# A change to a kernel

A Trainium2 kernel in raw Bass. Each change is traced through the code before it is run; then its result is given, and at the end why.

## The inputs

From the reference program:

~~~python
D_MODEL = 1024
BATCH = 1
SEQ = 1024
DEPTH = 1
CHUNK = 64
N_MEM = 256
EPS = 1e-6
GDN_HEADS = 4
GDN_DK = 128
GDN_DV = 128
CONV_K = 4
DSA_HEADS = 8
DSA_HD = 64
IDX_HEADS = 16
IDX_HD = 64
TOPK_MAX = 256
XA_HEADS = 4
XA_HD = 128
D_FF = ((8 * D_MODEL + 3 * 256 - 1) // (3 * 256)) * 256
GDN_KEY_DIM = GDN_HEADS * GDN_DK
GDN_VAL_DIM = GDN_HEADS * GDN_DV
GDN_CONV_CH = 2 * GDN_KEY_DIM + GDN_VAL_DIM
DSA_DIM = DSA_HEADS * DSA_HD
IDX_Q_DIM = IDX_HEADS * IDX_HD
IN_SPLITS = (GDN_CONV_CH, GDN_VAL_DIM, GDN_HEADS, GDN_HEADS,
             DSA_DIM, DSA_DIM, DSA_DIM, IDX_Q_DIM, IDX_HD, IDX_HEADS)
D_IN = GDN_CONV_CH + GDN_VAL_DIM + 2 * GDN_HEADS + 3 * DSA_DIM + IDX_Q_DIM + IDX_HD + IDX_HEADS
D_MIX = GDN_VAL_DIM + DSA_DIM
XA_DIM = XA_HEADS * XA_HD
kernel_name = "hybrid_gdn_dsa_memxattn_block"
_drawn_inputs = setup_inputs
def setup_inputs(seed: int = 0) -> dict:
    key = jax.random.key(seed)
    ks = jax.random.split(key, 24)
    f32 = jnp.float32
    def dense(k, fan_in, fan_out):
        return jax.random.normal(k, (DEPTH, fan_in, fan_out), f32) * fan_in ** -0.5
    def gain(k, n):
        return 1.0 + 0.02 * jax.random.normal(k, (DEPTH, n), f32)
    x = jax.random.normal(ks[0], (BATCH, SEQ, D_MODEL), f32)
    mem = jax.random.normal(ks[1], (BATCH, N_MEM, D_MODEL), f32)
    dt = jnp.exp(jax.random.uniform(ks[6], (DEPTH, GDN_HEADS), f32, np.log(1e-3), np.log(1e-1)))
    return {
        "x": x,
        "mem": mem,
        "g_mix": gain(ks[2], D_MODEL),
        "w_in": dense(ks[3], D_MODEL, D_IN),
        "conv_w": jax.random.normal(ks[4], (DEPTH, CONV_K, GDN_CONV_CH), f32) * CONV_K ** -0.5,
        "a_log": jnp.log(jax.random.uniform(ks[5], (DEPTH, GDN_HEADS), f32, 1.0, 16.0)),
        "dt_bias": dt + jnp.log(-jnp.expm1(-dt)),
        "g_gdn_out": gain(ks[7], GDN_DV),
        "g_q_dsa": gain(ks[8], DSA_HD),
        "g_k_dsa": gain(ks[9], DSA_HD),
        "w_out": dense(ks[10], D_MIX, D_MODEL),
        "g_xattn": gain(ks[11], D_MODEL),
        "g_mem": gain(ks[12], D_MODEL),
        "w_xq": dense(ks[13], D_MODEL, XA_DIM),
        "w_xkv": dense(ks[14], D_MODEL, 2 * XA_DIM),
        "g_xq": gain(ks[15], XA_HD),
        "g_xk": gain(ks[16], XA_HD),
        "w_xo": dense(ks[17], XA_DIM, D_MODEL),
        "g_ffn": gain(ks[18], D_MODEL),
        "w_gu": dense(ks[19], D_MODEL, 2 * D_FF),
        "w_down": dense(ks[20], D_FF, D_MODEL),
    }
def setup_inputs(seed=0):
    import zlib
    import numpy as np
    out = dict(_drawn_inputs(seed))
    spreads = {}
    factors = {'g_gdn_out': 6.555,
     'g_q_dsa': 8.0,
     'g_k_dsa': 8.0,
     'g_xattn': 8.0,
     'g_mem': 8.0,
     'g_xq': 8.0,
     'g_xk': 8.0,
     'g_ffn': 4.264}
    for name, (base, spread) in spreads.items():
        noise = np.random.default_rng([zlib.crc32(name.encode()), seed]).standard_normal(out[name].shape)
        drawn = base * np.exp(spread * noise) if base else spread * noise
        out[name] = __import__('jax').numpy.asarray(drawn.astype(out[name].dtype))
    for name, factor in factors.items():
        out[name] = (out[name] * factor).astype(out[name].dtype)
    return out
~~~

## The kernel

This version passes the check below. Parts that the changes do not touch are left out, as marked.

~~~python
from contextlib import ExitStack
import concourse.bass as bass
from concourse import mybir
F32 = mybir.dt.float32
F32R = mybir.dt.float32r
ALU = mybir.AluOpType
ACT = mybir.ActivationFunctionType
AX = mybir.AxisListType.X
P = 128
SEQ, D, N_MEM = 1024, 1024, 256
CHUNK = 64
KT = D // P
TT = SEQ // P
BANK = 512
HALVES = SEQ // BANK
EPS = 1e-6
GH, GD = 4, 128
SH, SD = 8, 64
# ... lines 19 to 31 left out
RING = 3
class Steps:
    def __init__(self, sem, names):
        self.sem, self.names, self.n = sem, list(names), 0
        self.at = {x: i + 1 for i, x in enumerate(self.names)}
    def value(self, name, rnd=0):
        return rnd * len(self.names) + self.at[name]
    def mark(self, ins, name, rnd=0):
        self.n += 1
        assert self.n == self.value(name, rnd), (name, rnd, self.n)
        ins.then_inc(self.sem, 1)
        return ins
    def wait(self, eng, name, rnd=0):
        eng.wait_ge(self.sem, self.value(name, rnd))
def chunks(n):
    return [(c, min(BANK, n - c)) for c in range(0, n, BANK)]
def build_layer(nc, x, mem, g_mix, w_in, conv_w, a_log, dt_bias, g_gdn_out, g_q_dsa, g_k_dsa, w_out,
                g_xattn, g_mem, w_xq, w_xkv, g_xq, g_xk, w_xo, g_ffn, w_gu, w_down, out):
    ctx = ExitStack()
    with ctx:
        base = (nc.sbuf_base + 63) // 64 * 64
        def at(name, shape, kb, dt=F32):
            return nc.alloc_sbuf_tensor_at(name, shape, dt, offset=base + int(kb * KB))
        def sem(name):
            return ctx.enter_context(nc.semaphore(name))
        def steps(name, names):
# ... lines 58 to 63 stand in the diff
            t = at(name, [P, cols], cur[0])
            cur[0] += (cols * 4 + 31) // 32 * 32 / KB
            return t
        ident = small("ident", P)
# ... lines 68 to 74 left out
        gB = small("gB", D)
        half_ones = small("half_ones", 2 * P)
        blk2 = small("blk2", 2)
        ones1 = small("ones1", 2)
        zero1 = small("zero1", 2)
        eps_t = small("eps_t", 2)
        wba = small("wba", TT * 24)
        top8 = small("top8", 16)
        ss = small("ss", 128)
        sd = small("sd", 128)
        rs = small("rs", 128)
# ... lines 86 to 97 left out
        WR = at("WR", [P, RING, 1024], 20)
        WS = at("WS", [P, RING, 2, 1024], 32, F32R)
        HS = at("HS", [P, 2, KT, SEQ], 56, F32R)
        X = at("X", [P, TT, D], 120)
        xn = at("xn", [P, 2, D], 152)
        junk = at("junk", [P, 2, D], 160)
# ... lines 104 to 125 left out
        S = at("S", [P, 2, BANK], 116)
# ... lines 127 to 135 left out
        yB = at("yB", [P, 4, SEQ], 152)
        vtok = at("vtok", [P, TT, BANK], 56)
# ... lines 138 to 149 stand in the diff
        PTx = at("PTx", [P, 4, 2, BANK], 104)
        AS = at("AS", [P, 2, 2, SEQ], 168, F32R)
# ... lines 152 to 154 left out
        w_in0, w_out0, w_xq0, w_xkv0, w_xo0, w_gu0, w_dn0 = (
            a[0] for a in (w_in, w_out, w_xq, w_xkv, w_xo, w_gu, w_down))
        def cols_of(w, c, n=P):
            return w[:, bass.ds(c, n)].rearrange("(k p) c -> p k c", p=P)
        units = ["small"]
        units += [cols_of(w_in0, C_IQ + a * P) for a in range(8)]
        N_QKV = len(units)
        units += [cols_of(w_in0, C_QKV + a * P) for a in range(12)]
        N_Z = len(units)
        units += [cols_of(w_in0, C_Z + a * P) for a in range(4)]
        units += [cols_of(w_in0, C_DQ + a * P) for a in range(12)]
# ... lines 166 to 173 stand in the diff
        N_FF = len(units)
        PER = 6
        assert PER % RING == 0
        ups, pairs, freed = {}, {}, []
        for n in range(N_FF):
# ... lines 179 to 185 left out
        landed = [sem(f"w_landed{i}") for i in range(RING)]
# ... lines 187 to 192 left out
        unit_done = sem("unit_done")
        down_out = sem("down_out")
        down_add = sem("down_add")
        up_freed = sem("up_freed")
        consts = sem("consts")
        x_in = [sem(f"x_in{i}") for i in range(4)]
        row_in = sem("row_in")
        gB_in = sem("gB_in")
# ... lines 201 to 208 left out
        def link(key, eng, chain, ins):
            linked[key] += 1
# ... lines 211 to 229 stand in the diff
                    act.wait_ge(m.ss, t - 1)
                act.activation(junk[:, t % 2, :], m.X[:, t, :], ACT.Square,
                               accum_out=ss[:, t:t + 1]).then_inc(m.ss, 1)
                act.wait_ge(m.ss, t + 1)
                act.activation(sd[:, t:t + 1], ss[:, t:t + 1], ACT.Sqrt, bias=eps_t[:, 0:1],
# ... lines 235 to 269 stand in the diff
            if m >= 2:
                pe.wait_ge(up_freed, m - 1)
            for half, (c, w) in enumerate(chunks(width)):
                acc = ps[0:ncol, 2 * (m % 2) + half, 0:w]
                for k in range(KT):
                    hi, lo = (WS[:, n % RING, s, k * ncol:(k + 1) * ncol] for s in (0, 1))
                    pe.matmul(acc, lo, src[:, 0, k, c:c + w], start=(k == 0), stop=False)
                    pe.matmul(acc, hi, src[:, 1, k, c:c + w], start=False, stop=False)
                    mm = pe.matmul(acc, hi, src[:, 0, k, c:c + w], start=False, stop=(k == KT - 1))
                    if between and half * KT + k + 1 < HALVES * KT:
                        between(half * KT + k)
# ... lines 281 to 287 stand in the diff
                        pe.wait_ge(w_split, split - 1 + s)
                        ready(s)
                    for q in range(4):
                        t, h = (4 * r + q) // 2, q % 2
                        if s == 0 and (r or blk is not None):
                            pe.wait_ge(down_add, (0 if blk is None else blk) + 4 * r + q - 3)
                        whi, wlo = (WS[:, slots[s], a, h * BANK:(h + 1) * BANK] for a in (0, 1))
                        xhi, xlo = lhs(s, t)
                        acc = ps[:, 4 + q, :]
                        pe.matmul(acc, xlo, whi, start=(s == 0), stop=False)
                        pe.matmul(acc, xhi, wlo, start=False, stop=False)
# ... lines 299 to 305 stand in the diff
                if not first:
# ... lines 307 to 312 stand in the diff
        qi_lo = sem("qi_lo")
        dots_out, relu_out, acc_out = sem("dots_out"), sem("relu_out"), sem("score_acc")
# ... lines 315 to 321 left out
        topk = sem("topk")
# ... lines 323 to 333 stand in the diff
                    + ["sd", "ed", "erem", "last"])
        g0d = steps("g0_dve", ["z", "max", "sp", "g", "rs", "rq", "nbed"] + [f"n{e}" for e in range(16)])
        gp = steps("gdn_pe", ["k0", "k1", "v0", "v1", "GQ", "diff", "db0", "db1", "x0"]
# ... lines 337 to 359 left out
            ptc.append(ptc[-1] + len(chunks((t + 1) * P)))
# ... lines 361 to 367 stand in the diff
        x0a = steps("xq_act", [f"sq{u}" for u in range(4)] + ["sd"])
        x0d = steps("xq_dve", ["rs"] + [f"n{e}" for e in range(8)])
# ... lines 370 to 373 left out
        def bc(ap, shape):
            return ap.to_broadcast(shape)
# ... lines 376 to 401 left out
        def _(sp):
            def load(n, view=None, split_at=None):
                if n >= RING:
                    sp.wait_ge(w_split, n + 1 - RING)
                slot = n % RING
                if n == 0:
                    for c, w, d in ((C_IK, 80, 0), (C_B, 8, 80)):
                        sp.dma_start(WR[:, 0, 0:KT * N_SMALL].rearrange("p (k c) -> p k c", c=N_SMALL)[:, :, d:d + w],
                                     cols_of(w_in0, c, w)).then_inc(landed[0], 16)
                elif N_OUT <= n < N_KV or n >= N_XO:
                    sp.dma_start(WR[:, slot, :], units[n]).then_inc(landed[slot], 16)
# ... lines 413 to 430 stand in the diff
            back = d_dram.rearrange("(i u) p c -> i p u c", u=4)
            sp.dma_start(vraw[:, :, :], back[2]).then_inc(qk_in[2], 16)
            gp.wait(sp, "w1", 3)
            sp.dma_start(kD[:, :, :], back[1]).then_inc(qk_in[1], 16)
# ... lines 435 to 454 stand in the diff
                    slot = (N_FF + j) % RING
                    sp.wait_ge(w_split, g * PER + (N_FF + j + 1 - RING))
                    if j < 4:
                        c = g * 256 + (j // 2) * P + (j % 2) * D_FF
                        sp.dma_start(WR[:, slot, :].rearrange("p (k c) -> p k c", c=P),
                                     cols_of(w_gu0, c)).then_inc(landed[slot], 16)
                    else:
                        sp.dma_start(WR[:, slot, :], w_dn0[bass.ds(g * 256 + (j - 4) * P, P), :]).then_inc(landed[slot], 16)
            for t in range(TT):
                sp.wait_ge(down_add, 16 * (PAIRS_FF + FFG - 1) + 2 * t + 2)
                sp.dma_start(out[0, t * P:(t + 1) * P, :], X[:, t, :]).then_inc(out_sem, 16)
            sp.wait_ge(out_sem, 16 * TT)
        @block.gpsimd
        def _(pool):
# ... lines 469 to 484 left out
            def split(n_split, slot, land, free, cols):
# ... lines 486 to 488 left out
                hi, lo, w = WS[:, slot, 0, 0:cols], WS[:, slot, 1, 0:cols], WR[:, slot, 0:cols]
# ... lines 490 to 492 left out
            def split_of(n):
                free = None
                if n >= RING:
                    kind, count = freed[n - RING]
# ... lines 497 to 508 left out
            for r in (0, CHUNK):
# ... lines 510 to 512 left out
                for s in range(6):
                    w = 1 << s
                    lev = Lev[rows, s * CHUNK:(s + 1) * CHUNK].rearrange("p (b c) -> p b c", c=2 * w)[:, :, 0:w]
                    nb = CHUNK // (2 * w)
# ... lines 517 to 591 left out
        gO, gQ, gK, gXQ, gXK = (cols_t[:, c:c + 1] for c in (48, 53, 50, 54, 52))
# ... lines 593 to 598 left out
            return c // 4, slice(r0, r0 + CHUNK), r0, 4 * ((c % 4) // 2)
# ... lines 600 to 609 stand in the diff
            mm.then_inc(wba_tr, 1)
            pe.wait_ge(row_in, 16 * 10)
            pe.transpose(ps[:, 5, 0:53], stage[0:53, :], ident[0:53, 0:53]).then_inc(cols_ev, 1)
# ... lines 613 to 618 stand in the diff
                    e = a * PER_A + i
# ... lines 620 to 646 left out
            for e in range(16):
# ... lines 648 to 650 left out
                for q in range(4):
                    col = u * TT + half * 4 + q
# ... lines 653 to 662 left out
            def prep(b, part):
# ... lines 664 to 689 left out
                elif part == "decay":
                    ga.wait(pe, "gQ", b)
                    for j in range(2):
                        for q in range(4):
                            col = 8 * b + 4 * j + q
# ... lines 695 to 847 left out
                    out_tr(heads[i][0] - 1)
# ... lines 849 to 886 stand in the diff
                for t in range(TT):
                    mm = pe.matmul(ps[:, 4, u * TT + t:u * TT + t + 1], sqx[:, u, t * P:(t + 1) * P],
                                   ones1[:, 0:1], start=True, stop=True)
            x0p.mark(mm, "stat")
            x0d.wait(pe, "rs")
            for e in range(8):
# ... lines 893 to 895 left out
                for q in range(4):
                    col = u * TT + half * 4 + q
                    mm = pe.matmul(ps[:, e % 4, q * P:(q + 1) * P], bc(rs[:, col:col + 1], [P, P]), ident[:, :],
# ... lines 899 to 911 stand in the diff
                if t + 1 < TT:
# ... lines 913 to 921 left out
                if t % 4 == 3:
                    g = t // 4
                    pe.wait_ge(xpte, 2 * t + 2)
                    for h in range(4):
                        i = 4 * g + h
# ... lines 927 to 933 stand in the diff
            pe.wait_ge(xolo, 8)
            for p in range(2):
# ... lines 936 to 944 stand in the diff
                    pe.wait_ge(w_split, g * PER + (N_FF + j + 1))
# ... lines 946 to 949 left out
                    for half in range(HALVES):
                        c = slice(half * BANK, (half + 1) * BANK)
                        for k in range(KT):
                            hi, lo = (WS[:, slot, s, k * P:(k + 1) * P] for s in (0, 1))
# ... lines 954 to 956 left out
                    mm.then_inc(unit_done, 1)
# ... lines 958 to 961 left out
        def _(act):
# ... lines 963 to 969 stand in the diff
                act.activation(wT[0:24, c], ps[64:88, half, :], ACT.Copy)
# ... lines 971 to 976 stand in the diff
                    act.wait_ge(dots_out, (a - 1) * PER_A)
# ... lines 978 to 986 left out
            act.activation(wcol(0, IH), w4[:, :, 0:IH], ACT.Copy, scale=IH ** -0.5 * SD ** -0.5).then_inc(wba_ev, 1)
            act.activation(wcol(IH, 8), w4[:, :, IH:24], ACT.Copy).then_inc(wba_ev, 1)
# ... lines 989 to 991 left out
            act.activation(cols_t[:, 54:55], ps[:, 5, 51:52], ACT.Copy, scale=GD ** -0.5).then_inc(cols_sb, 1)
# ... lines 993 to 1001 left out
            def silu_of(u):
# ... lines 1003 to 1008 stand in the diff
                if u >= 2:
                    act.wait_ge(conv_ev, u - 1)
                act.activation(raw[:, u % 2, 3:3 + BANK], up_bank(n, 0), ACT.Copy)
                act.activation(raw[:, u % 2, 3 + BANK:3 + SEQ], up_bank(n, 1), ACT.Copy).then_inc(up_freed, 1)
# ... lines 1013 to 1016 left out
            for v in range(16):
                n = N_Z + v
                act.wait_ge(unit_done, ups[n] + 1)
# ... lines 1020 to 1024 left out
                ins.then_inc(up_freed, 1)
# ... lines 1026 to 1070 left out
            def squares(t):
# ... lines 1072 to 1074 left out
                for h in range(4):
                    ins = act.activation(gB[:, h * P:(h + 1) * P], QKV[:, h, t * P:(t + 1) * P], ACT.Square,
                                         accum_out=ss[:, 4 * t + h:4 * t + h + 1])
                ta.mark(ins, f"q{t}")
            def o_rms(i, t0, t1):
                ta.wait(act, f"q{t1 - 1}")
                ta.mark(act.activation(gtmp[:, 4 * t0:4 * t1], ss[:, 4 * t0:4 * t1], ACT.Sqrt, bias=eps_t[:, 0:1],
                                       scale=1.0 / GD), f"sd{i}")
            def dsa(part, e0, e1):
# ... lines 1084 to 1093 left out
                elif part == "sd":
                    d0p.wait(act, "st15")
                    d0a.mark(act.activation(sd[:, 0:128], ps[:, 7, 0:128], ACT.Sqrt, bias=eps_t[:, 0:1],
                                            scale=1.0 / SD), "sd")
# ... lines 1098 to 1120 left out
            def exp_of(i):
# ... lines 1122 to 1126 left out
                act.activation(L[:, i % 3, 0:n], L[:, i % 3, 0:n], ACT.Exp, bias=sm8[:, i % 4:i % 4 + 1],
                               accum_out=sm8[:, 8 + 8 * (t % 2) + h:9 + 8 * (t % 2) + h]).then_inc(ex, 1)
            def pt_of(i):
# ... lines 1130 to 1132 left out
                for k, (c, w) in enumerate(chunks((t + 1) * P)):
                    act.wait_ge(ptr, ptc[i] + k + 1)
                    act.activation(PT[:, i % 2, c:c + w], ps[:, 4 + (ptc[i] + k) % 2, 0:w], ACT.Copy).then_inc(pte, 1)
            N = len(heads)
            def y_tile(t):
                act.wait_ge(dtr, t + 1)
                act.activation(yB[:, :, t * P:(t + 1) * P], blocks(6 + t % 2), ACT.Copy).then_inc(dyb, 1)
# ... lines 1140 to 1146 left out
            y_tile(TT - 1)
            meet(1, act)
# ... lines 1149 to 1171 stand in the diff
            act.wait_ge(up_freed, ups[N_XO - 1] + 1)
            for u in range(4):
                x0a.mark(act.activation(sqx[:, u, :], qX[:, u, :], ACT.Square), f"sq{u}")
            x0p.wait(act, "stat")
            x0a.mark(act.activation(sd[:, 0:32], ps[:, 4, 0:32], ACT.Sqrt, bias=eps_t[:, 0:1], scale=1.0 / GD), "sd")
            def xprobs(t):
# ... lines 1178 to 1180 left out
                for h in range(4):
                    act.activation(Pb[:, t % 2, h * N_MEM:(h + 1) * N_MEM],
                                   ps[:, 2 * (t % 2) + h // 2, (h % 2) * N_MEM:(h % 2 + 1) * N_MEM], ACT.Exp,
                                   bias=sm8[:, 4 * (t % 2) + h:4 * (t % 2) + h + 1],
                                   accum_out=sm8[:, 8 + 4 * (t % 2) + h:9 + 4 * (t % 2) + h]).then_inc(xex, 1)
            xprobs(0)
            for t in range(TT):
# ... lines 1188 to 1195 left out
                if t % 4 == 3:
                    for h in range(4):
                        i = t - 3 + h
                        act.wait_ge(xo_, i + 1)
                        act.activation(HS[:, 0, h, (t // 4) * BANK:(t // 4 + 1) * BANK], ps[:, 6 + i % 2, :],
                                       ACT.Copy).then_inc(xohi, 1)
# ... lines 1202 to 1204 left out
            with act.Fori(0, FFG) as g:
                for f in range(2):
                    act.wait_ge(unit_done, g * 4 + (UPS_FF + 2 * f + 1))
# ... lines 1208 to 1212 left out
                    for half in range(HALVES):
                        c = slice(half * BANK, (half + 1) * BANK)
                        act.wait_ge(f_prod, g * 4 + (2 * f + half + 2))
                        act.activation(AS[:, f, 0, c], prod[:, c], ACT.Copy).then_inc(f_hi, 1)
        @block.vector
# ... lines 1218 to 1223 stand in the diff
                c = slice(half * BANK, (half + 1) * BANK)
                for r in (0, SD):
                    ins = dve.tensor_tensor(kI[r:r + SD, 1, c], ps[0:SD, half, :], kI[0:SD, 0, c].bitcast(F32),
                                            ALU.subtract)
            ins.then_inc(up_freed, 1)
            def queries_lo(a):
                for half in range(HALVES):
                    c = slice(half * BANK, (half + 1) * BANK)
                    dve.wait_ge(qi_hi, 2 * a + half + 1)
                    for j in range(2):
                        r, o = slice(SD * j, SD * j + SD), slice(SD * (1 - j), SD * (2 - j))
                        ins = dve.tensor_tensor(qI[o, a % 2, j, c], up_bank(a + 1, half)[r, :],
                                                qI[r, a % 2, j, c].bitcast(F32), ALU.subtract)
# ... lines 1237 to 1244 stand in the diff
                acc = score[:, EOFF[t] + c:EOFF[t] + c + w]
                weight = wba[:, t * 24 + 2 * a + j:t * 24 + 2 * a + j + 1]
                dve.wait_ge(relu_out, e + 1)
                if e < PER_J:
                    dve.tensor_scalar(acc, relu[:, e % 3, 0:w], weight, None, ALU.mult).then_inc(acc_out, 1)
# ... lines 1250 to 1292 left out
            g0d.mark(dve.tensor_tensor(gtmp[:, 64:96], gtmp[:, 64:96], gtmp[:, 32:64], ALU.add), "sp")
# ... lines 1294 to 1370 left out
                    sd_.mark(dve.tensor_tensor(new, Sl[:, :], ps[:, 6, :], ALU.add), "S", c)
                else:
                    sd_.mark(dve.tensor_copy(new, ps[:, 6, :]), "S", c)
# ... lines 1374 to 1417 left out
            def out_tile(t):
# ... lines 1419 to 1424 left out
                dve.tensor_tensor(dtok[:, :].rearrange("p (h c) -> p h c", c=SD),
                                  ps[:, 6 + t % 2, :].rearrange("p (h c) -> p h c", c=SD),
                                  bc(sm8[:, 24:32].unsqueeze(2), [P, SH, SD]), ALU.mult).then_inc(dnd, 1)
            for i, (t, h) in enumerate(heads):
# ... lines 1429 to 1438 left out
                dve.tensor_reduce(sm8[:, i % 4:i % 4 + 1], L[:, i % 3, 0:n], AX, ALU.max, negate=True).then_inc(mx, 1)
                if h == 2 and t:
# ... lines 1441 to 1462 stand in the diff
                u, c = e // 2, slice((e % 2) * BANK, (e % 2 + 1) * BANK)
                x0p.wait(dve, f"bc{e}")
                x0d.mark(dve.scalar_tensor_tensor(qX[:, u, c], qX[:, u, c], gXQ, ps[:, e % 4, :],
                                                  ALU.mult, ALU.mult), f"n{e}")
# ... lines 1467 to 1474 left out
            for t in range(TT):
# ... lines 1476 to 1480 left out
                dve.reciprocal(sm8[:, 24:28], sm8[:, 8 + 4 * (t % 2):12 + 4 * (t % 2)]).then_inc(xr, 1)
                dve.wait_ge(xr, t + 1)
                pv = Pb[:, t % 2, :].rearrange("p (h c) -> p h c", c=N_MEM)
                dve.tensor_tensor(pv, pv, bc(sm8[:, 24:28].unsqueeze(2), [P, 4, N_MEM]), ALU.mult).then_inc(xpn, 1)
                if t % 4 == 3:
                    for h in range(4):
                        i = t - 3 + h
                        c = slice((t // 4) * BANK, (t // 4 + 1) * BANK)
                        dve.wait_ge(xohi, i + 1)
# ... lines 1490 to 1497 stand in the diff
                for f in range(2):
                    dve.wait_ge(unit_done, g * 4 + (UPS_FF + 2 * f + 2))
                    dve.wait_ge(f_hi, g * 4 + (2 * f + 1))
                    dve.wait_ge(f_lo, g * 4 + (2 * f + 1))
                    for half in range(HALVES):
                        c = slice(half * BANK, (half + 1) * BANK)
                        dve.wait_ge(f_sil, g * 4 + (2 * f + half + 2))
                        dve.tensor_tensor(prod[:, c], sil[:, c], ps[:, 2 + half, :], ALU.mult).then_inc(f_prod, 1)
                    for half in range(HALVES):
                        c = slice(half * BANK, (half + 1) * BANK)
                        dve.wait_ge(f_hi, g * 4 + (2 * f + half + 2))
                        dve.tensor_tensor(AS[:, f, 1, c], prod[:, c], AS[:, f, 0, c].bitcast(F32),
                                          ALU.subtract).then_inc(f_lo, 1)
# ... lines 1511 to 1527 left out
~~~

## The check

Each version is built for the chip and then run in the instruction-level simulator with its race detector on. The run must end, and the outputs must be finite and agree with the reference within bounds. A version can fail by a data race, a semaphore race, a deadlock, NaN or inf, wrong values, a read of memory that it has not written, or a refusal by the build. The simulator fills memory that was never written with NaN and refuses most reads of bytes that still belong to an earlier tile.

## Change 1, to the kernel above

~~~diff
--- before.py
+++ after.py
@@ -58,6 +58,7 @@
             return Steps(sem(name), names)
         ps = ctx.enter_context(nc.psum_tensor("ps", [P, 8, BANK], F32))
         z_dram = nc.dram_tensor("z_spill", (GH, P, SEQ), F32, kind="Internal").ap()
+        kv_dram = nc.dram_tensor("kv_spill", (P, 2 * 4 * N_MEM), F32, kind="Internal").ap()
         d_dram = nc.dram_tensor("dsa_spill", (12, P, SEQ), F32, kind="Internal").ap()
         cur = [0.0]
         def small(name, cols):
@@ -138,12 +139,15 @@
         L = at("L", [P, 3, SEQ], 72)
         PT = at("PT", [P, 2, SEQ], 84)
         dtok = at("dtok", [P, BANK], 92)
-        M0 = at("M0", [P, 2, D], 186)
-        MS = at("MS", [P, 2, KT, N_MEM], 168, F32R)
-        sqk = at("sqk", [P, 4, N_MEM], 186)
-        kX = at("kX", [P, 4, N_MEM], 194)
-        vX = at("vX", [P, 4, N_MEM], 198)
-        vXt = at("vXt", [P, 2, BANK], 202)
+        KW = at("KW", [P, 2, 1024], 168)
+        M0 = at("M0", [P, 2, D], 176)
+        MT = at("MT", [P, KT, N_MEM], 184)
+        kr = at("kr", [P, 4, N_MEM], 194)
+        vr = at("vr", [P, 4, N_MEM], 198)
+        gM = at("gM", [P, D], 202)
+        sqk = at("sqk", [P, 4, N_MEM], 176)
+        kv0 = at("kv0", [P, 2, 4 * N_MEM], 140)
+        kvX = at("kvX", [P, 2, 4 * N_MEM], 192)
         qX = at("qX", [P, 4, SEQ], 168)
         sqx = at("sqx", [P, 4, SEQ], 56)
         Pb = at("Pb", [P, 2, 4 * N_MEM], 72)
@@ -166,8 +170,6 @@
         N_OUT = len(units)
         units += [w_out0[k * P:(k + 1) * P, :] for k in range(8)]
         N_KV = len(units)
-        units += [cols_of(w_xkv0, a * P) for a in range(8)]
-        N_XQ = len(units)
         units += [cols_of(w_xq0, a * P) for a in range(4)]
         N_XO = len(units)
         units += [w_xo0[k * P:(k + 1) * P, :] for k in range(4)]
@@ -211,19 +213,21 @@
             ins.then_inc(chain, 1)
             eng.wait_ge(chain, linked[key])
         class Norm:
-            def __init__(self, tag, X, n, dst, ready):
-                self.X, self.n, self.dst, self.ready = X, n, dst, ready
+            def __init__(self, tag, X, n, dst, ready, nb=4):
+                self.X, self.n, self.dst, self.ready, self.nb = X, n, dst, ready, nb
                 self.ss, self.sd, self.rs, self.xn, self.tr, self.hi, self.lo = (
                     sem(f"{tag}_{x}") for x in ("ss", "sd", "rs", "xn", "tr", "hi", "lo"))
+            def bank(self, t, j):
+                return 2 * (t % self.nb) + j
         def dst_of(m, part, t, j):
             return m.dst[:, part, 4 * j:4 * j + 4, t * P:(t + 1) * P]
         def blocks(bank):
             return ps[:, bank, :].rearrange("p (k c) -> p k c", c=P)
-        def norm_act(act, m):
+        def norm_act(act, m, after=None):
             def evac(t):
                 for j in range(2):
                     act.wait_ge(m.tr, 2 * t + j + 1)
-                    act.activation(dst_of(m, 0, t, j), blocks(2 * (t % 4) + j), ACT.Copy).then_inc(m.hi, 1)
+                    act.activation(dst_of(m, 0, t, j), blocks(m.bank(t, j)), ACT.Copy).then_inc(m.hi, 1)
             for t in range(m.n):
                 m.ready(act, t)
                 if t >= 2:
@@ -235,35 +239,42 @@
                                scale=1.0 / D).then_inc(m.sd, 1)
                 if t:
                     evac(t - 1)
+                if after:
+                    after(t)
             evac(m.n - 1)
+        def norm_dve_lo(dve, m, t):
+            for j in range(2):
+                dve.wait_ge(m.hi, 2 * t + j + 1)
+                dve.tensor_tensor(dst_of(m, 1, t, j), blocks(m.bank(t, j)),
+                                  dst_of(m, 0, t, j).bitcast(F32), ALU.subtract).then_inc(m.lo, 1)
+        def norm_dve_tile(dve, m, t, g_count):
+            if t == 0:
+                dve.wait_ge(gB_in, 16 * g_count)
+            dve.wait_ge(m.sd, t + 1)
+            dve.reciprocal(rs[:, t:t + 1], sd[:, t:t + 1]).then_inc(m.rs, 1)
+            dve.wait_ge(m.rs, t + 1)
+            if t >= 2:
+                dve.wait_ge(m.tr, 2 * (t - 1))
+            dve.scalar_tensor_tensor(xn[:, t % 2, :], m.X[:, t, :], rs[:, t:t + 1], gB[:, :],
+                                     ALU.mult, ALU.mult).then_inc(m.xn, 1)
+            if t:
+                norm_dve_lo(dve, m, t - 1)
         def norm_dve(dve, m, g_count):
-            def lo(t):
-                for j in range(2):
-                    dve.wait_ge(m.hi, 2 * t + j + 1)
-                    dve.tensor_tensor(dst_of(m, 1, t, j), blocks(2 * (t % 4) + j),
-                                      dst_of(m, 0, t, j).bitcast(F32), ALU.subtract).then_inc(m.lo, 1)
-            dve.wait_ge(gB_in, 16 * g_count)
             for t in range(m.n):
-                dve.wait_ge(m.sd, t + 1)
-                dve.reciprocal(rs[:, t:t + 1], sd[:, t:t + 1]).then_inc(m.rs, 1)
-                dve.wait_ge(m.rs, t + 1)
-                if t >= 2:
-                    dve.wait_ge(m.tr, 2 * (t - 1))
-                dve.scalar_tensor_tensor(xn[:, t % 2, :], m.X[:, t, :], rs[:, t:t + 1], gB[:, :],
-                                         ALU.mult, ALU.mult).then_inc(m.xn, 1)
-                if t:
-                    lo(t - 1)
-            lo(m.n - 1)
+                norm_dve_tile(dve, m, t, g_count)
+            norm_dve_lo(dve, m, m.n - 1)
+        def norm_pe_tile(pe, m, t):
+            pe.wait_ge(m.xn, t + 1)
+            if t >= m.nb:
+                pe.wait_ge(m.lo, 2 * (t + 1 - m.nb))
+            for j in range(2):
+                for k in range(4):
+                    mm = pe.transpose(ps[:, m.bank(t, j), k * P:(k + 1) * P],
+                                      xn[:, t % 2, (4 * j + k) * P:(4 * j + k + 1) * P], ident[:, :])
+                mm.then_inc(m.tr, 1)
         def norm_pe(pe, m):
             for t in range(m.n):
-                pe.wait_ge(m.xn, t + 1)
-                if t >= 4:
-                    pe.wait_ge(m.lo, 2 * (t - 3))
-                for j in range(2):
-                    for k in range(4):
-                        mm = pe.transpose(ps[:, 2 * (t % 4) + j, k * P:(k + 1) * P],
-                                          xn[:, t % 2, (4 * j + k) * P:(4 * j + k + 1) * P], ident[:, :])
-                    mm.then_inc(m.tr, 1)
+                norm_pe_tile(pe, m, t)
         def up_pe(pe, n, src, width, ncol=P, between=None):
             m = ups[n]
             pe.wait_ge(w_split, n + 1)
@@ -281,7 +292,7 @@
             mm.then_inc(unit_done, 1)
         def up_bank(n, half):
             return ps[:, 2 * (ups[n] % 2) + half, :]
-        def down_pe(pe, slots, split, blk, lhs, ready):
+        def down_pe(pe, slots, split, blk, lhs, ready, after=None):
             for r in range(4):
                 for s in range(2):
                     if r == 0:
@@ -299,7 +310,9 @@
                         mm = pe.matmul(acc, xhi, whi, start=False, stop=(s == 1))
                         if s == 1:
                             mm.then_inc(down_out, 1)
-        def down_dve(dve, blk, first=False):
+                if after:
+                    after(r)
+        def down_dve(dve, blk, first=False, after=None):
             for o in range(16):
                 t, h = o // 2, o % 2
                 dve.wait_ge(down_out, blk + o + 1)
@@ -307,6 +320,8 @@
                     dve.wait_ge(down_add, blk + o - 15)
                 xs = X[:, t, h * BANK:(h + 1) * BANK]
                 dve.tensor_tensor(xs, xs, ps[:, 4 + o % 4, :], ALU.add).then_inc(down_add, 1)
+                if after and h:
+                    after(t)
         small_ev = sem("small_evac")
         wba_tr, wba_ev = sem("wba_tr"), sem("wba_ev")
         qi_hi = sem("qi_hi")
@@ -323,11 +338,14 @@
         bias_ev = sem("logit_bias")
         cols_ev = sem("cols_tr")
         cols_sb = sem("cols_sb")
-        norm1 = Norm("n1", X, TT, HS, lambda e, t: e.wait_ge(x_in[t // 2], 16))
-        norm_m = Norm("nm", M0, 2, MS, lambda e, t: e.wait_ge(m_in, 16))
+        norm1 = Norm("n1", X, TT, HS, lambda e, t: e.wait_ge(x_in[t // 2], 16), 2)
+        nm_ss, nm_sd, nm_rs, nm_xn, nm_tr, nm_ev = (sem("nm_" + x) for x in ("ss", "sd", "rs", "xn", "tr", "ev"))
+        kw_in = [sem("kw_in0"), sem("kw_in1")]
+        kv_done, kv_ev = sem("kv_done"), sem("kv_evac")
+        gM_in, kv_out, kv_in = sem("gM_in"), sem("kv_stored"), sem("kv_in")
         m_in = sem("mem_in")
-        norm2 = Norm("n2", X, TT, HS, lambda e, t: e.wait_ge(down_add, 16 * 3 + 2 * t + 2))
-        norm3 = Norm("n3", X, TT, HS, lambda e, t: e.wait_ge(down_add, 16 * 5 + 2 * t + 2))
+        norm2 = Norm("n2", X, TT, HS, lambda e, t: e.wait_ge(down_add, 16 * 3 + 2 * t + 2), 2)
+        norm3 = Norm("n3", X, TT, HS, lambda e, t: e.wait_ge(down_add, 16 * 5 + 2 * t + 2), 2)
         LV = range(1, 6)
         g0p = steps("g0_pe", ["stat", "sums"] + [f"bc{e}" for e in range(16)])
         g0a = steps("g0_act", ["beta", "abs", "exp", "ln", "ea"] + [f"sq{u}" for u in range(8)]
@@ -361,7 +379,7 @@
         drp, dnd, dtr, dyb = sem("dsa_r"), sem("dsa_norm"), sem("dsa_tr"), sem("dsa_y")
         hs_hi, hs_lo = sem("hs_hi"), sem("hs_lo")
         xr_in = sem("x_again")
-        xkp = steps("xk_pe", ["stat", "bc0", "bc1", "v0", "v1"])
+        xkp = steps("xk_pe", ["stat", "v0", "v1", "bc0", "bc1"])
         xka = steps("xk_act", ["sq", "sd", "v0", "v1"])
         xkd = steps("xk_dve", ["rs", "n0", "n1"])
         x0p = steps("xq_pe", ["stat"] + [f"bc{e}" for e in range(8)])
@@ -413,18 +431,37 @@
                 else:
                     sp.dma_start(WR[:, slot, :].rearrange("p (k c) -> p k c", c=P), units[n]).then_inc(landed[slot], 16)
             xv = x[0].rearrange("(t p) d -> p t d", p=P)
+            def load_kv(a):
+                if a >= 2:
+                    sp.wait_ge(kv_done, a - 1)
+                sp.dma_start(KW[:, a % 2, :].rearrange("p (k c) -> p k c", c=P),
+                             cols_of(w_xkv0, a * P)).then_inc(kw_in[a % 2], 16)
+            sp.dma_start(M0[:, :, :], mem[0].rearrange("(t p) d -> p t d", p=P)).then_inc(m_in, 16)
+            sp.dma_start(gM[:, :], g_mem[0:1, :].to_broadcast([P, D])).then_inc(gM_in, 16)
             for i in range(4):
                 sp.dma_start(X[:, 2 * i:2 * i + 2, :], xv[:, 2 * i:2 * i + 2, :]).then_inc(x_in[i], 16)
                 if i == 0:
                     sp.dma_start(gB[:, :], g_mix[0:1, :].to_broadcast([P, D])).then_inc(gB_in, 16)
+                    load_kv(0)
+                    load_kv(1)
             sp.dma_start(stage[0:48, :], conv_w[0].rearrange("k (u p) -> (k u) p", p=P)).then_inc(row_in, 16)
             for r, g, n in ((48, g_gdn_out, P), (49, g_q_dsa, SD), (50, g_k_dsa, SD), (51, g_xq, P), (52, g_xk, P)):
                 for c in range(0, P, n):
                     sp.dma_start(stage[r:r + 1, c:c + n], g[0:1, :]).then_inc(row_in, 16)
             sp.dma_start(dtB[:, :], dt_bias[0:1, :].to_broadcast([P, 4])).then_inc(row_in, 16)
             sp.dma_start(alB[:, :], a_log[0:1, :].to_broadcast([P, 4])).then_inc(row_in, 16)
-            for n in range(N_OUT + 2 * RING):
+            for n in range(RING):
                 load(n)
+            for a in range(2, 8):
+                load_kv(a)
+            for n in range(RING, RING + 2):
+                load(n)
+            xkd.wait(sp, "n1")
+            xka.wait(sp, "v1")
+            sp.dma_start(kv_dram[:, :], kv0[:, :, :].rearrange("p a c -> p (a c)")).then_inc(kv_out, 16)
+            for n in range(RING + 2, N_OUT + 2 * RING):
+                load(n)
+            sp.wait_ge(kv_out, 16)
             for s in spilled:
                 sp.wait_ge(s, 16 * 8)
             sp.wait_ge(met, 3 * MEET_MIX)
@@ -435,20 +472,16 @@
             sp.dma_start(qD[:, :, :], back[0]).then_inc(qk_in[0], 16)
             sp.dma_start(zS[:, :, :], z_dram.rearrange("u p c -> p u c")).then_inc(z_in, 16)
             ta.wait(sp, f"q{TT - 1}")
-            sp.dma_start(gB[:, :], g_mem[0:1, :].to_broadcast([P, D])).then_inc(gB_in, 16)
+            sp.dma_start(gB[:, :], g_xattn[0:1, :].to_broadcast([P, D])).then_inc(gB_in, 16)
             sp.wait_ge(met, 3 * MEET_DSA)
             sp.dma_start(X[:, :, :], xv).then_inc(xr_in, 16)
-            sp.wait_ge(hs_lo, 8)
-            sp.dma_start(M0[:, :, :], mem[0].rearrange("(t p) d -> p t d", p=P)).then_inc(m_in, 16)
+            sp.wait_ge(hs_lo, 4)
+            sp.dma_start(kvX[:, :, :].rearrange("p a c -> p (a c)"), kv_dram[:, :]).then_inc(kv_in, 16)
             for n in range(N_OUT + 2 * RING, N_KV + 2 * RING):
-                load(n)
-            sp.wait_ge(norm_m.xn, 2)
-            sp.dma_start(gB[:, :], g_xattn[0:1, :].to_broadcast([P, D])).then_inc(gB_in, 16)
-            for n in range(N_KV + 2 * RING, N_XQ + 2 * RING):
                 load(n)
             sp.wait_ge(norm2.xn, TT)
             sp.dma_start(gB[:, :], g_ffn[0:1, :].to_broadcast([P, D])).then_inc(gB_in, 16)
-            for n in range(N_XQ + 2 * RING, N_FF):
+            for n in range(N_KV + 2 * RING, N_FF):
                 load(n)
             with sp.Fori(0, FFG) as g:
                 for j in range(PER):
@@ -600,10 +633,45 @@
         @block.tensor
         def _(pe):
             pe.wait_ge(consts, 1)
-            norm_pe(pe, norm1)
+            for t in range(2):
+                pe.wait_ge(nm_xn, t + 1)
+                for j in range(2):
+                    for k in range(4):
+                        mm = pe.transpose(ps[:, 4 + 2 * t + j, k * P:(k + 1) * P],
+                                          xn[:, t, (4 * j + k) * P:(4 * j + k + 1) * P], ident[:, :])
+                    mm.then_inc(nm_tr, 1)
+            for a in range(8):
+                norm_pe_tile(pe, norm1, a)
+                pe.wait_ge(nm_ev, 4)
+                pe.wait_ge(kw_in[a % 2], 16 * (a // 2 + 1))
+                if a >= 4:
+                    pe.wait_ge(kv_ev, a - 3)
+                for k in range(KT):
+                    mm = pe.matmul(ps[:, 4 + a % 4, 0:N_MEM], KW[:, a % 2, k * P:(k + 1) * P], MT[:, k, :],
+                                   start=(k == 0), stop=(k == KT - 1))
+                mm.then_inc(kv_done, 1)
             pe.wait_ge(norm1.lo, 2 * TT)
             up_pe(pe, 0, HS, SEQ, N_SMALL)
+            pe.wait_ge(kv_ev, 8)
+            xka.wait(pe, "sq")
+            for a in range(4):
+                for mt in range(2):
+                    mm = pe.matmul(ps[:, 6, 2 * a + mt:2 * a + mt + 1], sqk[:, a, mt * P:(mt + 1) * P],
+                                   ones1[:, 0:1], start=True, stop=True)
+            xkp.mark(mm, "stat")
+            for mt in range(2):
+                for a in range(4):
+                    mm = pe.transpose(ps[:, 4 + mt, a * P:(a + 1) * P], vr[:, a, mt * P:(mt + 1) * P], ident[:, :])
+                xkp.mark(mm, f"v{mt}")
             up_pe(pe, 1, HS, SEQ)
+            xkd.wait(pe, "rs")
+            for j in range(2):
+                for q in range(4):
+                    col = 4 * j + q
+                    mm = pe.matmul(ps[:, 6 + j, q * P:(q + 1) * P], bc(rs[:, 64 + col:65 + col], [P, P]), ident[:, :],
+                                   start=True, stop=True)
+                xkp.mark(mm, f"bc{j}")
+            xka.wait(pe, "v1")
             pe.wait_ge(small_ev, 2)
             for t in range(TT):
                 mm = pe.transpose(ps[:, 4, t * 24:(t + 1) * 24], wT[0:24, t * P:(t + 1) * P], ident[0:24, 0:24])
@@ -613,6 +681,7 @@
             up_pe(pe, 2, HS, SEQ)
             pe.wait_ge(wba_ev, 2)
             pe.wait_ge(cols_sb, 1)
+            xkd.wait(pe, "n1")
             for a in range(8):
                 pe.wait_ge(qi_lo, a + 1)
                 def dots(i):
@@ -849,38 +918,22 @@
             values(N - 1)
             out_tr(TT - 1)
             meet(0, pe)
+            def norm_beside(m):
+                def after(r):
+                    for t in ((), (0,), (1, 2), (3, 4))[r]:
+                        norm_pe_tile(pe, m, t)
+                return after
+            def norm_after(m):
+                for t in range(5, TT):
+                    norm_pe_tile(pe, m, t)
+                pe.wait_ge(m.lo, 2 * TT)
             for p in range(4):
                 n = N_OUT + 2 * p
                 down_pe(pe, [n % RING, (n + 1) % RING], n + 2, 16 * p if p else None,
                         lambda s, t: [HS[:, a, 2 * p + s, t * P:(t + 1) * P] for a in (0, 1)],
-                        lambda s: pe.wait_ge(hs_lo, 2 * p + s + 1))
-            norm_pe(pe, norm_m)
-            pe.wait_ge(norm_m.lo, 4)
-            for n in range(N_KV, N_XQ):
-                up_pe(pe, n, MS, N_MEM)
-            xka.wait(pe, "sq")
-            for a in range(4):
-                for mt in range(2):
-                    mm = pe.matmul(ps[:, 4, 2 * a + mt:2 * a + mt + 1], sqk[:, a, mt * P:(mt + 1) * P],
-                                   ones1[:, 0:1], start=True, stop=True)
-            xkp.mark(mm, "stat")
-            xkd.wait(pe, "rs")
-            for j in range(2):
-                for q in range(4):
-                    col = 4 * j + q
-                    mm = pe.matmul(ps[:, 6 + j, q * P:(q + 1) * P], bc(rs[:, col:col + 1], [P, P]), ident[:, :],
-                                   start=True, stop=True)
-                xkp.mark(mm, f"bc{j}")
-            pe.wait_ge(up_freed, ups[N_XQ - 1] + 1)
-            for mt in range(2):
-                for a in range(4):
-                    mm = pe.transpose(ps[:, 4 + mt, a * P:(a + 1) * P], vX[:, a, mt * P:(mt + 1) * P], ident[:, :])
-                xkp.mark(mm, f"v{mt}")
-            xka.wait(pe, "v1")
-            xkd.wait(pe, "n1")
-            norm_pe(pe, norm2)
-            pe.wait_ge(norm2.lo, 2 * TT)
-            for n in range(N_XQ, N_XO):
+                        lambda s: pe.wait_ge(hs_lo, 2 * p + s + 1), norm_beside(norm2) if p == 3 else None)
+            norm_after(norm2)
+            for n in range(N_KV, N_XO):
                 up_pe(pe, n, HS, SEQ)
             for u in range(4):
                 x0a.wait(pe, f"sq{u}")
@@ -899,13 +952,14 @@
                                    start=True, stop=True)
                 x0p.mark(mm, f"bc{e}")
             x0d.wait(pe, "n7")
+            pe.wait_ge(kv_in, 16)
             def xlogits(t):
                 if t >= 2:
                     pe.wait_ge(xex, 4 * (t - 1))
                 for h in range(4):
                     b0 = 2 * (t % 2) + h // 2
                     mm = pe.matmul(ps[:, b0, (h % 2) * N_MEM:(h % 2 + 1) * N_MEM], qX[:, h, t * P:(t + 1) * P],
-                                   kX[:, h, :], start=True, stop=True)
+                                   kvX[:, 0, h * N_MEM:(h + 1) * N_MEM], start=True, stop=True)
                 mm.then_inc(xlg, 1)
             xlogits(0)
             for t in range(TT):
@@ -927,7 +981,7 @@
                         if i >= 2:
                             pe.wait_ge(xolo, i - 1)
                         for mt in range(2):
-                            mm = pe.matmul(ps[:, 6 + i % 2, :], vXt[:, mt, h * P:(h + 1) * P], PTx[:, h, mt, :],
+                            mm = pe.matmul(ps[:, 6 + i % 2, :], kvX[:, 1, mt * BANK + h * P:mt * BANK + (h + 1) * P], PTx[:, h, mt, :],
                                            start=(mt == 0), stop=(mt == 1))
                         mm.then_inc(xo_, 1)
             pe.wait_ge(xpte, 2 * TT)
@@ -936,9 +990,8 @@
                 n = N_XO + 2 * p
                 down_pe(pe, [n % RING, (n + 1) % RING], n + 2, 16 * (4 + p),
                         lambda s, t: [HS[:, a, 2 * p + s, t * P:(t + 1) * P] for a in (0, 1)],
-                        lambda s: None)
-            norm_pe(pe, norm3)
-            pe.wait_ge(norm3.lo, 2 * TT)
+                        lambda s: None, norm_beside(norm3) if p else None)
+            norm_after(norm3)
             with pe.Fori(0, FFG) as g:
                 for j in range(4):
                     slot, b0 = (N_FF + j) % RING, 2 * (j % 2)
@@ -963,7 +1016,29 @@
             def clink(ins):
                 link("a", act, a_chain, ins)
             act.wait_ge(consts, 1)
-            norm_act(act, norm1)
+            act.wait_ge(m_in, 16)
+            for t in range(2):
+                act.activation(junk[:, t, :], M0[:, t, :], ACT.Square, accum_out=ss[:, 64 + t:65 + t]).then_inc(nm_ss, 1)
+                act.wait_ge(nm_ss, t + 1)
+                act.activation(sd[:, 64 + t:65 + t], ss[:, 64 + t:65 + t], ACT.Sqrt, bias=eps_t[:, 0:1],
+                               scale=1.0 / D).then_inc(nm_sd, 1)
+            def mem_act(t):
+                if t == 0:
+                    for i in range(4):
+                        act.wait_ge(nm_tr, i + 1)
+                        act.activation(MT[:, 4 * (i % 2):4 * (i % 2) + 4, (i // 2) * P:(i // 2 + 1) * P], blocks(4 + i),
+                                       ACT.Copy).then_inc(nm_ev, 1)
+                if t >= 2:
+                    kv_act(t - 2)
+            def kv_act(a):
+                act.wait_ge(kv_done, a + 1)
+                act.activation((kr if a < 4 else vr)[:, a % 4, :], ps[:, 4 + a % 4, 0:N_MEM], ACT.Copy).then_inc(kv_ev, 1)
+            norm_act(act, norm1, mem_act)
+            kv_act(6)
+            kv_act(7)
+            act.wait_ge(kv_ev, 4)
+            act.wait_ge(nm_xn, 2)
+            xka.mark(act.activation(sqk[:, :, :], kr[:, :, :], ACT.Square), "sq")
             act.wait_ge(unit_done, 1)
             for half in range(HALVES):
                 c = slice(half * BANK, (half + 1) * BANK)
@@ -971,6 +1046,11 @@
                 for r in (0, SD):
                     ins = act.activation(kI[r:r + SD, 0, c], ps[0:SD, half, :], ACT.Copy)
                 ins.then_inc(small_ev, 1)
+            xkp.wait(act, "stat")
+            xka.mark(act.activation(sd[:, 64:72], ps[:, 6, 0:8], ACT.Sqrt, bias=eps_t[:, 0:1], scale=1.0 / GD), "sd")
+            for mt in range(2):
+                xkp.wait(act, f"v{mt}")
+                xka.mark(act.activation(kv0[:, 1, mt * BANK:(mt + 1) * BANK], ps[:, 4 + mt, :], ACT.Copy), f"v{mt}")
             def queries(a):
                 act.wait_ge(unit_done, a + 2)
                 if a >= 2:
@@ -1003,6 +1083,7 @@
                 act.wait_ge(conv_ev, u + 1)
                 act.activation(QKV[:, u, :], cacc[:, u % 2, :], ACT.Silu).then_inc(silu_ev, 1)
             act.wait_ge(acc_out, len(entries))
+            act.wait_ge(kv_out, 16)
             for u in range(12):
                 n = N_QKV + u
                 act.wait_ge(unit_done, ups[n] + 1)
@@ -1149,23 +1230,9 @@
             for k in range(KT):
                 src = yA[:, k, :] if k < 4 else yB[:, k - 4, :]
                 act.activation(HS[:, 0, k, :], src, ACT.Copy).then_inc(hs_hi, 1)
-            norm_act(act, norm_m)
-            for a in range(8):
-                n = N_KV + a
-                act.wait_ge(unit_done, ups[n] + 1)
-                dst = kX if a < 4 else vX
-                act.activation(dst[:, a % 4, :], up_bank(n, 0)[:, 0:N_MEM], ACT.Copy).then_inc(up_freed, 1)
-                if a == 3:
-                    act.wait_ge(up_freed, ups[n] + 1)
-                    xka.mark(act.activation(sqk[:, :, :], kX[:, :, :], ACT.Square), "sq")
-            xkp.wait(act, "stat")
-            xka.mark(act.activation(sd[:, 0:8], ps[:, 4, 0:8], ACT.Sqrt, bias=eps_t[:, 0:1], scale=1.0 / GD), "sd")
-            for mt in range(2):
-                xkp.wait(act, f"v{mt}")
-                xka.mark(act.activation(vXt[:, mt, :], ps[:, 4 + mt, :], ACT.Copy), f"v{mt}")
             norm_act(act, norm2)
             for u in range(4):
-                n = N_XQ + u
+                n = N_KV + u
                 act.wait_ge(unit_done, ups[n] + 1)
                 act.activation(qX[:, u, 0:BANK], up_bank(n, 0), ACT.Copy)
                 act.activation(qX[:, u, BANK:SEQ], up_bank(n, 1), ACT.Copy).then_inc(up_freed, 1)
@@ -1218,6 +1285,13 @@
         def _(dve):
             def clink(ins):
                 link("d", dve, d_chain, ins)
+            dve.wait_ge(gM_in, 16)
+            for t in range(2):
+                dve.wait_ge(nm_sd, t + 1)
+                dve.reciprocal(rs[:, 64 + t:65 + t], sd[:, 64 + t:65 + t]).then_inc(nm_rs, 1)
+                dve.wait_ge(nm_rs, t + 1)
+                dve.scalar_tensor_tensor(xn[:, t, :], M0[:, t, :], rs[:, 64 + t:65 + t], gM[:, :],
+                                         ALU.mult, ALU.mult).then_inc(nm_xn, 1)
             norm_dve(dve, norm1, 1)
             for half in range(HALVES):
                 dve.wait_ge(small_ev, half + 1)
@@ -1237,8 +1311,15 @@
                 ins.then_inc(qi_lo, 1)
                 dve.wait_ge(qi_lo, a + 1)
                 dve.sem_inc(up_freed, 1)
+            xka.wait(dve, "sd")
+            xkd.mark(dve.reciprocal(rs[:, 64:72], sd[:, 64:72]), "rs")
             queries_lo(0)
             dve.wait_ge(wba_ev, 2)
+            dve.wait_ge(cols_sb, 1)
+            for j in range(2):
+                xkp.wait(dve, f"bc{j}")
+                xkd.mark(dve.scalar_tensor_tensor(kv0[:, 0, j * BANK:(j + 1) * BANK], kr[:, 2 * j:2 * j + 2, :].rearrange(
+                    "p a c -> p (a c)"), gXK, ps[:, 6 + j, :], ALU.mult, ALU.mult), f"n{j}")
             for e, (a, j, t, c, w) in enumerate(entries):
                 if e % PER_A == 0 and a + 1 < 8:
                     queries_lo(a + 1)
@@ -1441,22 +1522,23 @@
                     out_tile(t - 1)
             out_tile(TT - 1)
             meet(2, dve)
+            def norm_beside(m, g_count):
+                def after(t):
+                    if t >= 2:
+                        norm_dve_tile(dve, m, t - 2, g_count)
+                return after
+            def norm_after(m, g_count):
+                for t in (TT - 2, TT - 1):
+                    norm_dve_tile(dve, m, t, g_count)
+                norm_dve_lo(dve, m, TT - 1)
             for k in range(KT):
                 src = yA[:, k, :] if k < 4 else yB[:, k - 4, :]
                 dve.wait_ge(hs_hi, k + 1)
                 dve.tensor_tensor(HS[:, 1, k, :], src, HS[:, 0, k, :].bitcast(F32), ALU.subtract).then_inc(hs_lo, 1)
             dve.wait_ge(xr_in, 16)
             for p in range(4):
-                down_dve(dve, 16 * p, first=(p == 0))
-            norm_dve(dve, norm_m, 2)
-            xka.wait(dve, "sd")
-            xkd.mark(dve.reciprocal(rs[:, 0:8], sd[:, 0:8]), "rs")
-            for j in range(2):
-                xkp.wait(dve, f"bc{j}")
-                kv = kX[:, 2 * j:2 * j + 2, :]
-                xkd.mark(dve.scalar_tensor_tensor(kv, kv, gXK, ps[:, 6 + j, :].rearrange("p (a c) -> p a c", c=N_MEM),
-                                                  ALU.mult, ALU.mult), f"n{j}")
-            norm_dve(dve, norm2, 3)
+                down_dve(dve, 16 * p, first=(p == 0), after=norm_beside(norm2, 2) if p == 3 else None)
+            norm_after(norm2, 2)
             x0a.wait(dve, "sd")
             x0d.mark(dve.reciprocal(rs[:, 0:32], sd[:, 0:32]), "rs")
             for e in range(8):
@@ -1490,8 +1572,8 @@
                         dve.tensor_tensor(HS[:, 1, h, c], ps[:, 6 + i % 2, :], HS[:, 0, h, c].bitcast(F32),
                                           ALU.subtract).then_inc(xolo, 1)
             for p in range(2):
-                down_dve(dve, 16 * (4 + p))
-            norm_dve(dve, norm3, 4)
+                down_dve(dve, 16 * (4 + p), after=norm_beside(norm3, 3) if p else None)
+            norm_after(norm3, 3)
             for s in (f_prod, f_lo):
                 dve.sem_inc(s, 1)
             with dve.Fori(0, FFG) as g:
~~~

### Trace

1. Hunks in diff order.
- `kv_dram` is added.
- SBUF: `KW` 168-176 KB, `M0` 176-184, `MT` 184-192, `kr` 194-198, `vr` 198-202, `gM` 202-206, `sqk` 176-180, `kv0` 140-148, `kvX` 192-200.
- The eight KV units leave `units`; `N_KV` now starts the xq units.
- `Norm` gains `nb` and `bank`. `norm_act` gains `after`; the DVE and PE norm loops become per-tile functions.
- `down_pe` and `down_dve` gain `after`.
- `norm_m` is replaced by `nm_*`, `kw_in`, `kv_done`, `kv_ev`, `gM_in`, `kv_out`, `kv_in`; `xkp` is reordered.
- SP: mem, `gM` and KV weights load early; the spill of `kv0` and reload into `kvX` are added; one `gB` load goes.
- PE: memory transposes (banks 4-7), KV matmuls between norm1 tiles, K statistics, V transposes and broadcasts move early; norm2 and norm3 overlap the down projections; attention reads `kvX`.
- ACT and DVE: the matching parts move.

2. SBUF overlaps. `kv0` lies in `X` (120-152), tiles 5 and 6. Its first writer is ACT `v0`, behind `xkp` "v0". PE issues that after `pe.wait_ge(norm1.lo, 2 * TT)`, so all norm1 reads of `X` are over. `sqk` covers half of `M0`; ACT's own reads of `M0` are past `nm_ss`, and DVE's are covered by `act.wait_ge(nm_xn, 2)`. `kr` to `gM` fill 194-206 without overlapping one another. Tenants of these bytes in omitted lines cannot be tested.

3. Does bank reuse in norm1 hold with `nb=2`? Tile 0 uses banks 0,1, tile 1 uses 2,3, tile 2 returns to 0,1 and waits `m.lo >= 2`. DVE tile 1 issues `norm_dve_lo(0)`, giving lo=2, which follows ACT's hi=2. Tile 7 waits lo >= 12, tiles 0 to 5. KV matmuls use 4 + a % 4: a=4 waits `kv_ev >= 1`, a=7 waits 4. The first KV matmul waits `nm_ev >= 4`, so the memory transposes are evacuated. The banks close.

4. Can the interleaving deadlock? ACT at t=2 calls `kv_act(0)`, needing `kv_done >= 1`; PE emits that after norm1 tile 0. PE tile 2 needs lo=2, which needs ACT's `evac(0)` at t=1, reached after `mem_act(0)`. `load_kv(2)` waits `kv_done >= 1` and `load_kv(7)` waits 6; both `KW` slots are preloaded. PE waits 16, 32, 48, 64 on each slot, one transfer at a time because a reload follows the use. No cycle.

5. `xn` has two slots and a new earlier user. Memory writers on DVE: `dve.scalar_tensor_tensor(xn[:, t, :], M0[:, t, :], ...).then_inc(nm_xn, 1)` for t=0,1. PE readers: `xn[:, t, (4 * j + k) * P:...]` behind `pe.wait_ge(nm_xn, t + 1)`, reported by `nm_tr`. The next writer is `norm_dve_tile(dve, norm1, 0, 1)`, writing `xn[:, 0, :]`. Does anything make it wait for PE's reads of slot 0?

6. Its waits at t=0 are `gB_in >= 16`, `norm1.sd >= 1` and `norm1.rs >= 1`. The guard `if t >= 2: dve.wait_ge(m.tr, 2 * (t - 1))` is skipped, and it names norm1's counter anyway. No direct wait on `nm_tr` exists.

7. An indirect path? `norm1.sd` reaches 1 from ACT's Sqrt for tile 0. Before it, ACT has waited `consts`, `m_in`, its own `nm_ss`, `x_in[0]` and norm1's `ss`. The sole ACT wait on `nm_tr` is in `mem_act(0)`, called through `after(t)` after the Sqrt and its increment. `gB_in` comes from an SP transfer queued with no PE wait before it in the printed prologue. `rs` is DVE's own. Thus no happens-before edge runs from the PE transposes of `xn[:, 0, :]` to the DVE overwrite. DVE merely has to finish memory tile 1 first; if PE is held, for example by `pe.wait_ge(consts, 1)`, it can read x data where mem data was meant.

8. Slot 1 differs. norm1 tile 1 needs `sd >= 2`, from ACT at t=1, after `mem_act(0)` waited `nm_tr` up to 4. That write is ordered. Only tile 0 is exposed: a write after a read across two engines. The Trainium skill's overview states that engines run in parallel and synchronize only through semaphores, so issue order in the source gives nothing here.

9. K/V tail. PE marks stat, v0, v1, bc0, bc1 in the new `xkp` order. Bank 6 holds stat until ACT "sd"; bc0 follows `xkd` "rs", which follows "sd". Bank 4 is reused for the wba transposes after `xka` "v1". DVE's n0, n1 read banks 6,7 and PE's `xkd.wait(pe, "n1")` precedes the dots. SP stops after load(4) for n1; that needs only units 0 and 1, already loaded. No cycle here.

10. Spill and reload: SP waits n1 and v1 before storing; ACT waits `kv_out` before the convolution stage. `kvX` loads after `hs_lo >= 4` and `kv_out`, and PE waits `kv_in`. The layouts agree: K at h * N_MEM, V at mt * BANK + h * P.

11. norm2 beside down p=3: `after(1)` on PE handles tile 0, whose `HS` columns were last read at r=0. Tiles 1,2 follow r=2, tiles 3,4 follow r=3. ACT's `HS` writes wait `m.tr`, behind those matmuls in program order. DVE tile 2 runs at `after(4)`, needing o=9; PE has issued o up to 11. It advances. Banks 0-3 and 4-7 are disjoint. `gB_in` counts 1, 2, 3 match the loads. norm3 has the same shape.

12. Weighing: layout, banks, counts and overlap logic close where printed. What remains is the `xn[:, 0, :]` overwrite by norm1 tile 0 with no edge from the memory transposes. It comes early in the run and is unordered on every schedule, even if the timing spares the values. The forecast is a data race on `xn` slot 0 between PE's memory transposes and DVE's first norm1 write.

Verdict before the run: it fails with a data race (chance of passing: 8 in 100).

### Result

The version failed with a data race.

~~~text
RaceCondition: Single-core race (core 0)
WRITE(xn_83) without proper synchronization with prior op READ(xn_83) which is PE instruction #1, but this WRITE is only synchronized with PE instructions through #0.
Prior Instruction I-953 :  PE Matmult wait:S[nm_xn]>=1 out=[dt.float32@ps_set+2048:[[4096, 128], [1, 128]]] in=[dt.float32@ident_49_set:[[128, 128], [1, 128]], dt.float32@xn_83_set:[[2048, 128], [1, 128]]] start_tensor_calc=True stop_tensor_calc=True is_transpose=True tile_size=(128, 128) tile_position=(0, 0) 
Current Instruction I-10425 : DVE TensorScalarPtr wait:S[n1_rs]>=1 out=[dt.float32@xn_83_set:[[2048, 128], [1, 1024]]] in=[dt.float32@X_82_set:[[8192, 128], [1, 1024]], dt.float32@rs_67_set:[[128, 128], [1, 1]], dt.float32@gB_57_set:[[1024, 128], [1, 1024]]] op0=AluOpType.mult reverse0=False op1=AluOpType.mult reverse1=False apply_transpose=False is_tensor_scalar_addr=False is_scalar_tensor_tensor=True is_tensor_tensor_scan=False negate_second_output=False  update:S[n1_xn]++1
~~~

## Trying a fix

Steps 5 to 7 found this fault. I-953 is PE's memory transpose of `xn` slot 0, behind `nm_xn` >= 1; I-10425 is DVE's tile-0 write into it, behind `n1_rs` >= 1. The write is synchronized only through PE #0, one short of read #1. It needs `nm_tr`.

~~~diff
--- before.py
+++ after.py
@@ -1293,4 +1293,5 @@
                 dve.scalar_tensor_tensor(xn[:, t, :], M0[:, t, :], rs[:, 64 + t:65 + t], gM[:, :],
                                          ALU.mult, ALU.mult).then_inc(nm_xn, 1)
+            dve.wait_ge(nm_tr, 4)
             norm_dve(dve, norm1, 1)
             for half in range(HALVES):
~~~

Two groups per memory tile bring `nm_tr` to 4, so the wait covers every PE read of both `xn` slots before DVE reuses either. PE needs only `consts` and `nm_xn` for these transposes, and DVE has already issued both `nm_xn` increments, so no cycle forms. No count or space changes. The printed overlap, bank and spill orders close; the remaining risk is a left-out tenant of the moved buffers or a later race hidden by this one. Chance of passing: 85 in 100.

The patched version passed the check.

The run confirms the repair in the simulator; the patched version was not run on a chip. It cures the fault by waiting for PE's reads. A count of 2 would already order slot 0, by the code (not run), since slot 1 is ordered through ACT. The count of 4 gives up only the overlap of DVE's work on norm1 tile 0, its reciprocal and its write, with the second memory tile's transposes. No other place of this kind shows in the printed lines.

## Why change 1 failed

A buffer may be written again only after its last reader on another engine has finished. The Trainium skill's overview says that engines run in parallel and synchronize only through semaphores. Before the change norm1 was the first printed user of `xn`, so its first two tiles had no earlier reader to wait for.

On a chip the same order is missing: if PE lags, x values enter `MT` in place of normalized memory. How often it would show was not run.

The trace in hindsight. The forecast holds, and one remark in step 7 is false: `pe.wait_ge(consts, 1)` cannot be what holds PE while DVE overwrites the slot. ACT also waits for `consts` before its first memory Sqrt, and DVE waits for `nm_sd` and `norm1.sd` from ACT, so DVE is held as well. PE would have to lag after `consts`; the missing edge is the same. Steps 5, 6 and 8 decided it, with the path search of step 7. The patched version, which adds one wait, shows in the simulator that nothing else stopped this change, including the overlaps of step 2 whose other tenants are in left-out lines; step 2 said openly that those could not be tested. The trace named no second fault, and none showed.

To carry over. When a new producer and reader are put in front of a loop that reuses the same buffer slots, check the loop's first trips slot by slot: guards such as `if t >= 2` skip them and count only the loop's own semaphore, and another engine's wait helps only if it precedes the increment that is relied on.
